# A change to a kernel

A Trainium2 kernel in raw Bass. Each change is traced through the code before it is run; then its result is given, and at the end why.

## The inputs

From the reference program:

~~~python
D_MODEL = 2048
BATCH = 1
SEQ = 256
DEPTH = 1
N_ATTN_HEADS = 8
ATTN_HEAD_DIM = 128
ATTN_WIDTH = N_ATTN_HEADS * ATTN_HEAD_DIM
Q_BLOCK = 128
LRU_WIDTH = D_MODEL // 2
LRU_BLOCKS = 8
LRU_BLOCK = LRU_WIDTH // LRU_BLOCKS
CONV_WIDTH = 4
LRU_C = 8.0
D_FF = ((8 * D_MODEL // 3 + 255) // 256) * 256
N_MOD = 9
EPS = 1e-6
IN_WIDTHS = (ATTN_WIDTH, ATTN_WIDTH, ATTN_WIDTH, LRU_WIDTH, LRU_WIDTH, D_MODEL, D_MODEL)
IN_TOTAL = sum(IN_WIDTHS)
IN_SPLITS = tuple(int(s) for s in np.cumsum(IN_WIDTHS)[:-1])
kernel_name = "hybrid_stickbreak_rglru_macaron_adaln"
_drawn_inputs = setup_inputs
def setup_inputs(seed: int = 0) -> dict:
    key = jax.random.key(seed)
    ks = jax.random.split(key, 24)
    f32 = jnp.float32
    def nrm(k, shape, std):
        return jax.random.normal(k, shape, f32) * std
    u = jax.random.uniform(ks[13], (DEPTH, LRU_WIDTH), f32, 0.9, 0.999)
    a0 = u ** (1.0 / LRU_C)
    lam = jnp.log(a0) - jnp.log1p(-a0)
    return {
        "x": nrm(ks[0], (BATCH, SEQ, D_MODEL), 1.0),
        "c": nrm(ks[1], (BATCH, D_MODEL), 1.0),
        "w_ada": nrm(ks[2], (DEPTH, D_MODEL, N_MOD * D_MODEL), 0.5 * D_MODEL ** -0.5),
        "b_ada": nrm(ks[3], (DEPTH, N_MOD * D_MODEL), 0.01),
        "norm_ffn1": 1.0 + nrm(ks[4], (DEPTH, D_MODEL), 0.01),
        "w_ffn1_in": nrm(ks[5], (DEPTH, D_MODEL, 2 * D_FF), D_MODEL ** -0.5),
        "w_ffn1_out": nrm(ks[6], (DEPTH, D_FF, D_MODEL), D_FF ** -0.5),
        "norm_mix": 1.0 + nrm(ks[7], (DEPTH, D_MODEL), 0.01),
        "w_in": nrm(ks[8], (DEPTH, D_MODEL, IN_TOTAL), D_MODEL ** -0.5),
        "conv_w": nrm(ks[9], (DEPTH, CONV_WIDTH, LRU_WIDTH), CONV_WIDTH ** -0.5),
        "conv_b": nrm(ks[10], (DEPTH, LRU_WIDTH), 0.01),
        "w_rg_gate": nrm(ks[11], (DEPTH, LRU_BLOCKS, LRU_BLOCK, LRU_BLOCK), LRU_BLOCK ** -0.5),
        "b_rg_gate": nrm(ks[12], (DEPTH, LRU_WIDTH), 0.01),
        "w_in_gate": nrm(ks[14], (DEPTH, LRU_BLOCKS, LRU_BLOCK, LRU_BLOCK), LRU_BLOCK ** -0.5),
        "b_in_gate": nrm(ks[15], (DEPTH, LRU_WIDTH), 0.01),
        "lru_lambda": lam,
        "w_branch_attn": nrm(ks[16], (DEPTH, ATTN_WIDTH, D_MODEL), ATTN_WIDTH ** -0.5),
        "w_branch_lru": nrm(ks[17], (DEPTH, LRU_WIDTH, D_MODEL), LRU_WIDTH ** -0.5),
        "w_out": nrm(ks[18], (DEPTH, D_MODEL, D_MODEL), D_MODEL ** -0.5),
        "norm_ffn2": 1.0 + nrm(ks[19], (DEPTH, D_MODEL), 0.01),
        "w_ffn2_in": nrm(ks[20], (DEPTH, D_MODEL, 2 * D_FF), D_MODEL ** -0.5),
        "w_ffn2_out": nrm(ks[21], (DEPTH, D_FF, D_MODEL), D_FF ** -0.5),
        "norm_final": 1.0 + nrm(ks[22], (D_MODEL,), 0.01),
    }
def setup_inputs(seed=0):
    import zlib
    import numpy as np
    out = dict(_drawn_inputs(seed))
    spreads = {}
    factors = {'b_ada': 5.525,
     'norm_ffn1': 8.0,
     'norm_mix': 8.0,
     'conv_b': 8.0,
     'w_rg_gate': 2.8,
     'b_rg_gate': 64.0,
     'b_in_gate': 59.212,
     'norm_ffn2': 56.606,
     'norm_final': 31.828}
    for name, (base, spread) in spreads.items():
        noise = np.random.default_rng([zlib.crc32(name.encode()), seed]).standard_normal(out[name].shape)
        drawn = base * np.exp(spread * noise) if base else spread * noise
        out[name] = __import__('jax').numpy.asarray(drawn.astype(out[name].dtype))
    for name, factor in factors.items():
        out[name] = (out[name] * factor).astype(out[name].dtype)
    return out
~~~

## The kernel

This version passes the check below. Parts that the changes do not touch are left out, as marked.

~~~python
from contextlib import ExitStack
import concourse.bass as bass
from concourse import mybir
ALU = mybir.AluOpType
ACT = mybir.ActivationFunctionType
AX = mybir.AxisListType
F32 = mybir.dt.float32
F32R = mybir.dt.float32r
BF16 = mybir.dt.bfloat16
P = 128
COLS = 512
RING = 4
JOB = 1024
MASKED = -1e30
def macaron_layer(nc, x, c, w_ada, b_ada, norm_ffn1, w_ffn1_in, w_ffn1_out, norm_mix, w_in,
                  conv_w, conv_b, w_rg_gate, b_rg_gate, w_in_gate, b_in_gate, lru_lambda,
                  w_branch_attn, w_branch_lru, w_out, norm_ffn2, w_ffn2_in, w_ffn2_out,
                  norm_final, out):
    D = x.shape[2]
    S = x.shape[1]
    TB = S // P
    KT = D // P
    FF = w_ffn1_out.shape[1]
    W = w_branch_attn.shape[1]
    HEADS = W // P
    TAPS = conv_w.shape[1]
    EPS = 1e-6
    SCALE = float(P) ** -0.5
    assert TB == 2 and KT == 16 and FF % COLS == 0 and HEADS == 8 and TAPS == 4
    IN_SUBS = KT // 2
    PAIRS = FF // COLS
    OUT_SUBS = FF // P // 2
    BR_SUBS = HEADS // 2
    N_OUT = D // COLS
    PROJ = 10
    GATES = 2 * N_OUT
    G_FFN = [0, 0]
    G_MIX = PAIRS * 2 * IN_SUBS + N_OUT * OUT_SUBS
    G_GATES = G_MIX + PROJ * IN_SUBS
    G_BR = G_GATES + GATES * IN_SUBS
    G_OUT = G_BR + N_OUT * 2 * BR_SUBS
    G_FFN[1] = G_OUT + N_OUT * IN_SUBS
    assert all(g % RING == 0 for g in (G_MIX, G_GATES, G_BR, G_OUT, G_FFN[1]))
    UNITS = KT
    JOBS = [(2, 0), (2, 1), (3, 0), (3, 1), (4, 0), (4, 1), (6, 0), (6, 1), (7, 0), (7, 1),
            (5, 0), (5, 1), (8, 0), (8, 1)]
    UNITS_BEFORE = N_OUT * UNITS
    HEAD_RING = 8
    LOOP_JOBS = (PAIRS - 3) // 2
    HEAD_CHUNKS = [(0, 6), (FF, 2), (COLS, 0)]
    HEAD_SUBS = 2 * len(HEAD_CHUNKS)
    LOAD_BEHIND = [[6, 8, 10, 12, 16, 18]] * (N_OUT - 1) + [[15, 15, 15, 15, 16, 16]]
    SPLIT_BEHIND = [[8, 10, 12, 14, 20, 22]] * (N_OUT - 1) + [[15, 15, 19, 19, 20, 20]]
    assert PAIRS % 2 == 1 and (HEAD_SUBS * N_OUT) % RING == 0
    def head_subs(behind, q, u):
        return [HEAD_SUBS * o + i for o in range(q + 1) if o < N_OUT
                for i, at in enumerate(behind[o]) if at == UNITS * (q - o) + u]
    def units_after(j, window):
        step = {32: 1.75, 24: 1.25}[window]
        return [u for u in range(UNITS) if int(u * step) == j]
    def job_col(job):
        mod, half = JOBS[job]
        return mod * D + half * JOB
    def subs(w):
        return w[0].rearrange("(s q p) n -> s p q n", q=2, p=P)
# ... lines 66 to 73 left out
    with ctx:
        def sb(name, shape, dt=F32):
            return ctx.enter_context(nc.sbuf_tensor(name, shape, dt))
        def sem(name):
            return ctx.enter_context(nc.semaphore(name))
# ... lines 79 to 88 left out
        ident = sb("ident", [P, P])
# ... lines 90 to 103 left out
        GAIN, SHIFT = [0, 2, 4], [1, 3, 5]
        mod_at = {1: 0, 0: 1, 4: 2, 3: 3, 7: 4, 6: 5}
        def region(*tensors):
            with ExitStack() as r:
                return [r.enter_context(nc.sbuf_tensor(n, s, d)) for n, s, d in tensors]
# ... lines 109 to 111 left out
        head_ring, head_acc, x_turned, xn_h = region(
            ("head_ring", [P, HEAD_RING, JOB], F32), ("head_acc", [P, 4, JOB], F32),
            ("x_turned", [P, KT, S], F32), ("xn_h", [P, TB, D], F32))
        xn, = region(("xn", [P, TB, D], F32))
# ... lines 116 to 128 left out
        ps = ctx.enter_context(nc.psum_tensor("ps", [P, 8, COLS], F32))
        w_gate_r = gate_row[:, 0:HEADS * P].rearrange("p (n d) -> p n d", n=HEADS)
        w_gate_i = gate_row[:, HEADS * P:].rearrange("p (n d) -> p n d", n=HEADS)
        A_NORM = [0, 16, 32]
        A_BIAS = {1: 48, 0: 64, 4: 80, 3: 96}
        B_TAP, B_CONVB, B_BR, B_BI, B_LAM = 0, 32, 40, 48, 56
        B_BIAS = {7: 64, 6: 80}
        SMALLS = len(A_NORM) + len(A_BIAS) + 5 + len(B_BIAS)
        def bias_cols(mod, half):
            t, at = (colA, A_BIAS[mod]) if mod in A_BIAS else (colB, B_BIAS[mod])
            return t[:, at + 8 * half:at + 8 * half + 8]
# ... lines 140 to 167 left out
        xn_ready = sem("xn_ready")
        xn_first = sem("xn_first")
        block_summed = sem("block_summed")
        xn_turned = sem("xn_turned")
        x_kept = sem("x_kept")
        y_ready = sem("y_ready")
# ... lines 174 to 207 left out
        T_FFN = [0, PAIRS + 8 + N_OUT]
        T_MIX = PAIRS
        T_BR = PAIRS + 8
        L_FFN = [0, PAIRS + N_OUT]
        L_BR = PAIRS
        R_FFN, R_OUT = [0, 2 * N_OUT], N_OUT
        job0_of = {"ffn_out": LOOP_JOBS, "proj": 8, "br": 11, "ffn2": 12}
        OUT_JOBS = 8 - LOOP_JOBS
        REST = (IN_SUBS + N_OUT * OUT_SUBS) // OUT_JOBS
        assert REST * OUT_JOBS == IN_SUBS + N_OUT * OUT_SUBS
        PIECES = IN_SUBS
        def y_space(q):
            return (stage, tm)[q // 2 % 2][:, (q % 2) * 2 * S:(q % 2 + 1) * 2 * S].rearrange("p (k s) -> p k s", s=S)
        def sqs(stage_no):
            return 8 * stage_no
        block = ctx.enter_context(nc.Block())
        @block.sync
        def _(sp_):
            def load_w(view, s, col, g, j, first=False):
                if not first:
                    sp_.wait_ge(lo_split, g - RING + 1)
                sp_.dma_start(w_raw[:, j % RING, :].rearrange("p (q n) -> p q n", q=2),
                              view[s, :, :, bass.ds(col, COLS)]).then_inc(w_landed[j % RING], 16)
            def load_unit(col, n, u, at=None):
                sp_.wait_ge(unit_added, n - 1)
                src = v_ada[:, u, bass.ds(col, JOB)] if at is None else \
                    v_ada[:, bass.ds(at, 1), bass.ds(col, JOB)].rearrange("p a n -> p (a n)")
                sp_.dma_start(ada_ring[:, u % 2, :], src).then_inc(ada_landed[u % 2], 16)
            def load_bias(job):
                mod, half = JOBS[job]
                sp_.dma_start(gate_row[0:1, half * JOB:(half + 1) * JOB],
                              v_bada[:, mod, half * JOB:(half + 1) * JOB]).then_inc(bias_landed, 16)
# ... lines 240 to 253 left out
            def head_weights(q, u):
                for g in head_subs(LOAD_BEHIND, q, u):
                    o, i = divmod(g, HEAD_SUBS)
                    load_w(v_ffn_in[0], 2 * o + i % 2, HEAD_CHUNKS[i // 2][0], g, g, first=(g < RING))
# ... lines 258 to 270 left out
            def ffn(f):
                g0 = G_FFN[f]
                if f == 0:
                    load_bias(0)
                    load_bias(1)
                else:
                    for j in range(IN_SUBS):
                        load_w(v_ffn_in[f], j, 0, g0 + j, j)
                    sp_.wait_ge(resid_added, TB * (R_OUT + N_OUT))
                    load_bias(12)
                    load_bias(13)
                    for j in range(2 * IN_SUBS):
                        load_w(v_ffn_in[f], j % IN_SUBS, (FF, COLS)[j // IN_SUBS], g0 + IN_SUBS + j, j)
                for j in range(2 * IN_SUBS):
                    load_w(v_ffn_in[f], j % IN_SUBS, (FF + COLS, 2 * COLS)[j // IN_SUBS],
                           g0 + 3 * IN_SUBS + j, j)
                def pairs(lo, hi, job0):
                    with sp_.Fori(lo, hi) as b:
                        for j in range(4 * IN_SUBS):
                            ch = j // IN_SUBS
                            col = b * (2 * COLS) + [FF + 2 * COLS, 3 * COLS, FF + 3 * COLS, 4 * COLS][ch]
                            load_w(v_ffn_in[f], j % IN_SUBS, col, g0 + 5 * IN_SUBS + b * (4 * IN_SUBS) + j, j)
                            if job0 is not None:
                                for u in units_after(j, 32):
                                    load_unit(b * JOB + job_col(job0), b * UNITS + UNITS_BEFORE + job0 * UNITS + u, u)
                if f == 0:
                    pairs(0, LOOP_JOBS, 0)
                else:
                    pairs(0, 2, job0_of["ffn2"])
                    pairs(2, LOOP_JOBS, None)
                g = g0 + IN_SUBS * (2 * PAIRS - 1)
                for i in range(IN_SUBS + N_OUT * OUT_SUBS):
                    if i < IN_SUBS:
                        load_w(v_ffn_in[f], i, FF + (PAIRS - 1) * COLS, g + i, i)
                    else:
                        n, j = divmod(i - IN_SUBS, OUT_SUBS)
                        load_w(v_ffn_out[f], j, n * COLS, g + i, i)
                    if f == 0:
                        job = job0_of["ffn_out"] + i // REST
                        for u in units_after(i % REST, REST):
                            load_unit(job_col(job), UNITS_BEFORE + job * UNITS + u, u)
            ffn(0)
            for ch in range(PROJ):
                for j in range(IN_SUBS):
                    i = ch * IN_SUBS + j
                    load_w(v_in, j, proj_col[ch], G_MIX + i, i)
                    if i == 2 * RING:
                        sp_.wait_ge(resid_added, TB * N_OUT)
                        for dst, src in ((w_gate_r, w_rg_gate), (w_gate_i, w_in_gate)):
                            sp_.dma_start(dst, src[0].rearrange("n c d -> c n d")).then_inc(lru_w_landed, 16)
                    for u in units_after((i - IN_SUBS) % 32, 32) if ch in range(1, 9) else ():
                        job = job0_of["proj"] + (i - IN_SUBS) // 32
# ... lines 323 to 359 left out
        def _(pool):
            n_step = [0]
            def step(ins):
                n_step[0] += 1
                ins.then_inc(pool_step, 1)
                pool.wait_ge(pool_step, n_step[0])
            step(pool.memset(ident[:, :], 0.0))
# ... lines 367 to 377 left out
            pool.wait_ge(consts_made, 6)
            pool.tensor_copy(ident_bf[:, :], ident[:, :]).then_inc(consts_made, 1)
            pool.memset(spare[:, 0:1], 0.0).then_inc(acc_free, 1)
            def finish_job(job):
# ... lines 382 to 385 left out
                if mod in (2, 5, 8):
                    row = gate_row[:, half * JOB:(half + 1) * JOB]
                    pool.wait_ge(bias_landed, 16 * (2 if mod == 2 else 4 if mod == 5 else 6))
                    step(pool.tensor_tensor(acc[0:1, :], acc[0:1, :], row[0:1, :], ALU.add))
                    pool.partition_all_reduce(row, acc[:, :], P, bass.bass_isa.ReduceOp.add).then_inc(acc_free, 1)
# ... lines 391 to 409 left out
            def fetch_head(h):
                pool.tensor_copy(q_one[:, :], q_t[:, bass.ds(h, 1), :].rearrange("p a s -> p (a s)")).then_inc(head_fetched, 1)
                pool.tensor_copy(v_one[:, :, :], v_tok[:, :, bass.ds(h * P, P)]).then_inc(head_fetched, 1)
# ... lines 413 to 425 left out
        def _(act):
            def round_hi(g, j, first=False):
                act.wait_ge(w_landed[j % RING], (g - j) * (16 // RING) + 16 * (j // RING + 1))
                if not first:
                    act.wait_ge(sub_multiplied, g - RING + 1)
                act.copy(w_hi[:, j % RING, :], w_raw[:, j % RING, :]).then_inc(hi_rounded, 1)
            def square(stage_no, i, t, n):
                if sqs(stage_no) + i:
                    act.wait_ge(squared, sqs(stage_no) + i)
                act.activation(tm[:, 0:COLS], resid[:, t, n * COLS:(n + 1) * COLS], ACT.Square,
                               accum_out=ssq[:, t, n:n + 1]).then_inc(squared, 1)
            def square_chunk(stage_no, n, r0):
                for t in range(TB):
                    act.wait_ge(resid_added, TB * (r0 + n) + t + 1)
                    square(stage_no, TB * n + t, t, n)
            def root(stage_no):
                act.wait_ge(ss_ready, stage_no + 1)
                act.activation(stat[:, 1, :], stat[:, 0, :], ACT.Sqrt, scale=1.0 / D, bias=eps[:, :]).then_inc(rms_ready, 1)
            def norm_piece(q, dst, blocks=range(TB)):
                cols = slice(q * 2 * P, (q + 1) * 2 * P)
                for t in blocks:
                    ins = act.activation(dst[:, t, cols], resid[:, t, cols], ACT.Copy, scale=stat[:, 2, t:t + 1])
                ins.then_inc(xn_ready, 1)
            def round_y(stage_no, q):
                act.wait_ge(y_ready, PIECES * stage_no + q + 1)
                act.copy(act_hi[:, 2 * q:2 * q + 2, :], y_space(q)).then_inc(y_hi, 1)
            def round_turned(dst, k, count):
                act.wait_ge(turned, count)
                act.copy(dst[:, bass.ds(k, 4), :], ps[:, 4:6, :].rearrange("p b (k s) -> p (b k) s", s=S)).then_inc(turn_hi, 1)
# ... lines 455 to 457 left out
                act.wait_ge(x_landed[t], 16)
                for n in range(4):
                    square(0, 4 * t + n, t, n)
            act.wait_ge(consts_made, 1)
            root(0)
            act.wait_ge(rstd_ready, 1)
            for q in range(PIECES + 1):
                if q < PIECES:
                    norm_piece(q, xn_h)
                if q:
                    act.wait_ge(xn_turned, q)
                    act.copy(x_turned[:, 2 * q - 2:2 * q, :],
                             ps[:, q - 1, :].rearrange("p (k s) -> p k s", s=S)).then_inc(x_kept, 1)
                if q % 2:
                    round_hi(q // 2, q // 2, first=True)
            act.wait_ge(x_kept, PIECES)
            for o in range(N_OUT):
                if o == 1:
                    act.wait_ge(lam_abs, 1)
                    act.activation(sp[:, 1, :], sp[:, 0, :], ACT.Exp, scale=-1.0).then_inc(lam_exp, 1)
                before_y = 2 if o == N_OUT - 1 else RING
                for i in range(before_y if o else 0):
                    round_hi(HEAD_SUBS * o + i, HEAD_SUBS * o + i)
                act.wait_ge(head_mods, o + 1)
                for q in (2 * o, 2 * o + 1):
                    if q >= 4:
                        act.wait_ge(y_lo, q - 3)
                    for k in range(2):
                        at = 2 * q + k
                        ins = act.activation(y_space(q)[:, k, :], x_turned[:, at, :], ACT.Identity,
                                             scale=mods[:, GAIN[0], at:at + 1], bias=mods[:, SHIFT[0], at:at + 1])
                    ins.then_inc(y_ready, 1)
                    round_y(0, q)
                for i in range(before_y, HEAD_SUBS):
                    round_hi(HEAD_SUBS * o + i, HEAD_SUBS * o + i)
            def ffn(f):
                g0, t0 = G_FFN[f], T_FFN[f]
                def silu(g, bank=0):
                    act.wait_ge(sub_multiplied, g)
                    act.activation(stage[:, :], ps[:, bank:bank + 2, :], ACT.Silu).then_inc(silu_done, 1)
                def pair(i, carried=False):
                    g = g0 + IN_SUBS + i * (2 * IN_SUBS)
                    for j in range(IN_SUBS):
                        round_hi(g + j, j)
                        if j == 2:
                            if carried:
                                act.wait_ge(tm_written, 1)
                            silu(g)
                        if carried and j == 4:
                            round_turned(hid_hi, 0, 1)
                    for j in range(IN_SUBS, 2 * IN_SUBS):
                        round_hi(g + j, j)
                        if j == IN_SUBS + 4:
                            round_turned(hid_hi, i * 4, t0 + 1 + i)
                if f == 0:
                    silu(HEAD_SUBS * N_OUT - 4, bank=HEAD_CHUNKS[0][1])
                else:
                    behind_norm(g0, R_OUT, 2)
                    pair(0)
                pair(1, carried=(f == 0))
                with act.Fori(2, PAIRS - 1) as i:
                    pair(i)
                g = g0 + IN_SUBS * (2 * PAIRS - 1)
                for j in range(IN_SUBS):
                    round_hi(g + j, j)
                    if j == 2:
                        silu(g)
                g += IN_SUBS
                for i in range(N_OUT * OUT_SUBS):
                    n, j = divmod(i, OUT_SUBS)
                    round_hi(g + i, i)
                    if i == 4:
                        round_turned(hid_hi, 4 * (PAIRS - 1), t0 + PAIRS)
                    if j == 3 and n:
                        square_chunk(1 if f == 0 else 3, n - 1, R_FFN[f])
            def last_chunk(r0, stage_no):
                act.activation(spare[:, 1:2], eps[:, :], ACT.Sqrt)
                square_chunk(stage_no, N_OUT - 1, r0)
                root(stage_no)
            def behind_norm(g, r0, stage_no):
                for j in range(RING - 1):
                    round_hi(g + j, j)
                last_chunk(r0, stage_no)
                act.wait_ge(rstd_ready, stage_no + 1)
                norm_piece(0, xn, blocks=(0,))
                norm_piece(1, xn)
                for q in range(PIECES):
                    round_y(stage_no, q)
                    if q + 2 < PIECES:
                        norm_piece(q + 2, xn)
                    if q == 1:
                        round_hi(g + RING - 1, RING - 1)
                for j in range(RING, IN_SUBS):
                    round_hi(g + j, j)
            ffn(0)
            def lru_gate(b):
                act.wait_ge(gates_summed, b + 1)
                bank = ps[:, 6 + b % 2, :]
                act.activation(lru_r[:, b, :], bank[:, 0:S], ACT.Sigmoid, bias=colB[:, B_BR + b:B_BR + b + 1])
                act.activation(lru_i[:, b, :], bank[:, S:2 * S], ACT.Sigmoid,
                               bias=colB[:, B_BI + b:B_BI + b + 1]).then_inc(gates_done, 1)
            def lru_decay(b):
                if b == 0:
                    act.wait_ge(gates_done, HEADS)
                act.activation(lru_t[:, b, :], lru_r[:, b, :], ACT.Tanh, scale=sp[:, 6, b:b + 1]).then_inc(decay_done, 1)
                act.activation(lru_r[:, b, :], lru_r[:, b, :], ACT.Exp, scale=sp[:, 7, b:b + 1]).then_inc(decay_done, 1)
            for ch in range(PROJ):
                for j in range(IN_SUBS):
# ... lines 566 to 568 left out
                    elif ch:
                        round_hi(G_MIX + i, i)
                    if ch == 9 and j == 2:
                        act.wait_ge(sub_multiplied, G_MIX + 9 * IN_SUBS)
                        act.copy(v_tok[:, :, 0:COLS], ps[:, 0:2, :]).then_inc(kept, 1)
                    if j == 4 and 1 <= ch <= 8:
                        d = (xr_t, gr_t, q_t, k_t)[(ch - 1) // 2][:, 4 * ((ch - 1) % 2):4 * ((ch - 1) % 2) + 4, :]
                        act.wait_ge(turned, T_MIX + ch)
                        act.activation(d, ps[:, 4:6, :].rearrange("p b (k s) -> p (b k) s", s=S),
                                       ACT.Gelu_apprx_tanh if ch in (3, 4) else ACT.Copy).then_inc(turn_kept, 1)
                    if ch == 4 and j >= RING:
                        lru_gate(j - RING)
                    if ch == 5 and j < RING:
                        lru_gate(j + RING)
                    if ch == 6:
                        lru_decay(j)
# ... lines 585 to 611 left out
            def keep_gate(cc, s):
                act.activation(sg_merge[:, bass.ds(cc, 1), :].rearrange("p a n -> p (a n)"),
                               ps[:, s:s + 2, :], ACT.Sigmoid).then_inc(kept, 1)
# ... lines 615 to 642 left out
        def _(dve):
            n_step = [0]
            def step(ins, wait=True):
                n_step[0] += 1
                ins.then_inc(dve_step, 1)
                if wait:
                    dve.wait_ge(dve_step, n_step[0])
            def split_lo(g, j):
                dve.wait_ge(hi_rounded, g + 1)
                dve.tensor_tensor(w_lo[:, j % RING, :], w_raw[:, j % RING, :],
                                  w_hi[:, j % RING, :].bitcast(F32), ALU.subtract).then_inc(lo_split, 1)
            def add_unit(n, u, dst, src, landed, count, jobs_before=None):
                dve.wait_ge(landed, count)
                if u == 0:
                    if jobs_before is not None:
                        dve.wait_ge(acc_free, jobs_before + 1)
                    dve.tensor_scalar(dst, src, ccol[:, 0:1], None, ALU.mult).then_inc(unit_added, 1)
                else:
                    dve.wait_ge(unit_added, n)
                    dve.scalar_tensor_tensor(out=dst, in0=src, scalar=ccol[:, u:u + 1], in1=dst,
                                             op0=ALU.mult, op1=ALU.add).then_inc(unit_added, 1)
            def job_unit(job, u):
                add_unit(job * UNITS + (UNITS_BEFORE + u), u, acc[:, :], ada_ring[:, u % 2, :],
                         ada_landed[u % 2], job * (16 * UNITS // 2) + 16 * (u // 2 + 1), jobs_before=job)
            def job_unit_at(job, b, u):
                dve.wait_ge(ada_landed[u % 2], b * 32 + 16 * (job * UNITS // 2 + u // 2 + 1))
                dve.wait_ge(unit_added, b * 4 + (UNITS_BEFORE + job * UNITS + u))
                dve.scalar_tensor_tensor(out=acc[:, :], in0=ada_ring[:, u % 2, :], scalar=ccol[:, bass.ds(b * 4 + u, 1)],
                                         in1=acc[:, :], op0=ALU.mult, op1=ALU.add).then_inc(unit_added, 1)
            def sum_squares(stage_no):
                dve.wait_ge(squared, sqs(stage_no + 1))
                dve.tensor_reduce(stat[:, 0, :], ssq[:, :, :], AX.X, ALU.add).then_inc(ss_ready, 1)
            def rstd(stage_no):
                dve.wait_ge(rms_ready, stage_no + 1)
                dve.reciprocal(stat[:, 2, :], stat[:, 1, :]).then_inc(rstd_ready, 1)
            def y_piece(stage_no, q):
                if q >= 4:
                    dve.wait_ge(y_lo, PIECES * stage_no + q - 3)
                src = ps[:, q, :].rearrange("p (k s) -> p k s", s=S)
                dve.wait_ge(xn_turned, PIECES * stage_no + q + 1)
                for k in range(2):
                    ins = dve.tensor_scalar(y_space(q)[:, k, :], src[:, k, :],
                                            mods[:, GAIN[stage_no], 2 * q + k:2 * q + k + 1],
                                            mods[:, SHIFT[stage_no], 2 * q + k:2 * q + k + 1], ALU.mult, ALU.add)
                ins.then_inc(y_ready, 1)
            def y_low(stage_no, q):
                dve.wait_ge(y_hi, PIECES * stage_no + q + 1)
                dve.tensor_tensor(act_lo[:, 2 * q:2 * q + 2, :], y_space(q),
                                  act_hi[:, 2 * q:2 * q + 2, :].bitcast(F32), ALU.subtract).then_inc(y_lo, 1)
            def split_turned(hi, lo, k, count):
                dve.wait_ge(turn_hi, count)
                dve.tensor_tensor(lo[:, bass.ds(k, 4), :], ps[:, 4:6, :].rearrange("p b (k s) -> p (b k) s", s=S),
                                  hi[:, bass.ds(k, 4), :].bitcast(F32), ALU.subtract).then_inc(turn_lo, 1)
            def add_resid(n, g_end, half, stage_no=None):
                for t in range(TB):
                    if t == 0 and stage_no:
                        dve.wait_ge(block_summed, stage_no)
                    elif t == 0 or stage_no:
                        dve.wait_ge(sub_multiplied, g_end)
                    prod = stage[:, t * COLS:(t + 1) * COLS]
                    r = resid[:, t, n * COLS:(n + 1) * COLS]
                    step(dve.scalar_tensor_tensor(out=prod, in0=ps[:, 2 * (n % 2) + t, :], scalar=half,
                                                  in1=gate_row[:, n * COLS:(n + 1) * COLS],
                                                  op0=ALU.mult, op1=ALU.mult))
                    dve.tensor_tensor(r, r, prod, ALU.add).then_inc(resid_added, 1)
            def columns():
                dve.wait_ge(rows_turned, 1)
                step(dve.tensor_copy(colA[:, :], ps[:, 0, 0:112]), wait=False)
                step(dve.tensor_copy(colB[:, :], ps[:, 0, 128:224]))
                dve.memset(sp[:, 2, :], 0.0).then_inc(cols_ready, 1)
                lam = colB[:, B_LAM:B_LAM + HEADS]
                dve.scalar_tensor_tensor(out=sp[:, 0, :], in0=lam, scalar=-1.0, in1=lam,
                                         op0=ALU.mult, op1=ALU.max).then_inc(lam_abs, 1)
            def decay_rates():
# ... lines 717 to 729 left out
                step(dve.scalar_tensor_tensor(out=pw, in0=pw, scalar=2.0, in1=q_, op0=ALU.mult, op1=ALU.add))
                step(dve.tensor_scalar(sp[:, 6, :], pw, 8.0, None, ALU.mult), wait=False)
                step(dve.tensor_scalar(sp[:, 7, :], pw, -8.0, None, ALU.mult))
            def head_cols(o):
                dve.wait_ge(job_summed, o + 1)
                shift, gain = (mods[:, m, 4 * o:4 * o + 4] for m in (SHIFT[0], GAIN[0]))
                bias = {mod: bias_cols(mod, o // 2)[:, 4 * (o % 2):4 * (o % 2) + 4] for mod in (0, 1)}
                step(dve.tensor_tensor(gain, ps[:, 4, 8 * o + 4:8 * o + 8], bias[1], ALU.add), wait=False)
                step(dve.tensor_tensor(shift, ps[:, 4, 8 * o:8 * o + 4], bias[0], ALU.add))
                dve.scalar_tensor_tensor(out=gain, in0=gain, scalar=1.0, in1=colA[:, A_NORM[0] + 4 * o:A_NORM[0] + 4 * o + 4],
                                         op0=ALU.add, op1=ALU.mult).then_inc(head_mods, 1)
# ... lines 741 to 765 left out
            def ffn(f):
                g0, t0, l0 = G_FFN[f], T_FFN[f], L_FFN[f]
                def product(g, count):
                    dve.wait_ge(silu_done, count)
                    dve.wait_ge(sub_multiplied, g)
                    dve.tensor_tensor(tm[:, :].rearrange("p (t n) -> p t n", t=TB), ps[:, 2:4, :],
                                      stage[:, :].rearrange("p (t n) -> p t n", t=TB), ALU.mult).then_inc(tm_written, 1)
                def pair(i, j, carried=False):
                    g = g0 + IN_SUBS + i * (2 * IN_SUBS)
                    split_lo(g + j, j)
                    if carried and j == 1:
                        product(HEAD_SUBS * N_OUT - 2, 1)
                    if carried and j == 5:
                        split_turned(hid_hi, hid_lo, 0, 1)
                    if j == IN_SUBS + 2:
                        product(g + IN_SUBS, PAIRS * f + 1 + i)
                    if j == IN_SUBS + 4:
                        split_turned(hid_hi, hid_lo, i * 4, l0 + 1 + i)
                def pairs(lo, hi, job0):
                    with dve.Fori(lo, hi) as b:
                        for j in range(4 * IN_SUBS):
                            pair(b * 2 + (2 + j // (2 * IN_SUBS)), j % (2 * IN_SUBS))
                            if job0 is not None:
                                for u in units_after(j, 32):
                                    job_unit(b + job0, u)
                if f:
                    behind_norm(g0, 1.0, 2)
                    for j in range(2 * IN_SUBS):
                        pair(0, j)
                for j in range(2 * IN_SUBS):
                    pair(1, j, carried=(f == 0))
                if f == 0:
                    pairs(0, LOOP_JOBS, 0)
                else:
                    pairs(0, 2, job0_of["ffn2"])
                    pairs(2, LOOP_JOBS, None)
                def rest_units(i):
                    if f == 0:
                        for u in units_after(i % REST, REST):
                            job_unit(job0_of["ffn_out"] + i // REST, u)
                g = g0 + IN_SUBS * (2 * PAIRS - 1)
                for j in range(IN_SUBS):
                    split_lo(g + j, j)
                    rest_units(j)
                g += IN_SUBS
                for i in range(N_OUT * OUT_SUBS):
                    n, j = divmod(i, OUT_SUBS)
                    split_lo(g + i, i)
                    if i == 2:
                        product(g, PAIRS * (f + 1))
                    if i == 4:
                        split_turned(hid_hi, hid_lo, 4 * (PAIRS - 1), l0 + PAIRS)
                    if j == 2 and n:
                        if n == 1:
                            dve.wait_ge(mods_made, 2 if f == 0 else len(JOBS))
                        add_resid(n - 1, g + n * OUT_SUBS, 0.5)
                    rest_units(IN_SUBS + i)
            def behind_norm(g, half, stage_no):
                for j in range(RING - 1):
                    split_lo(g + j, j)
                add_resid(N_OUT - 1, g, half, stage_no)
                sum_squares(stage_no)
                rstd(stage_no)
                dve.wait_ge(rstd_ready, stage_no + 1)
                dve.tensor_scalar(xn[:, 1, 0:2 * P], resid[:, 1, 0:2 * P], stat[:, 2, 1:2], None,
                                  ALU.mult).then_inc(xn_first, 1)
                dve.wait_ge(mods_made, (6, 10)[stage_no - 1])
                for q in range(PIECES + 1):
                    if q < PIECES:
                        y_piece(stage_no, q)
                    if q:
                        y_low(stage_no, q - 1)
                    if q == 3:
                        split_lo(g + RING - 1, RING - 1)
                for j in range(RING, IN_SUBS):
                    split_lo(g + j, j)
            ffn(0)
            def conv(b0):
                dve.wait_ge(turn_kept, 1 + b0 // 4)
                for tap in range(TAPS - 1, -1, -1):
                    back = TAPS - 1 - tap
                    for b in range(b0, b0 + 4):
                        w = colB[:, B_TAP + tap * HEADS + b:B_TAP + tap * HEADS + b + 1]
                        if back == 0:
                            ins = dve.tensor_scalar(xc[:, b, :], xr_t[:, b, :], w, colB[:, B_CONVB + b:B_CONVB + b + 1],
                                                    ALU.mult, ALU.add)
                        else:
                            ins = dve.scalar_tensor_tensor(out=xc[:, b, back:S], in0=xr_t[:, b, 0:S - back], scalar=w,
                                                           in1=xc[:, b, back:S], op0=ALU.mult, op1=ALU.add)
                        if b == b0 + 3 and tap == 0:
                            ins.then_inc(conv_done, 1)
                        else:
                            step(ins, wait=(b == b0 + 3))
            def root_arg(b0):
                t, a, d = (v[:, b0:b0 + 4, :].rearrange("p b s -> p (b s)") for v in (lru_t, lru_r, xc))
                dve.wait_ge(decay_done, 2 * (b0 + 4))
                step(dve.tensor_tensor(d, a, a, ALU.mult))
                dve.scalar_tensor_tensor(out=t, in0=d, scalar=1.0, in1=t, op0=ALU.add, op1=ALU.mult).then_inc(root_in, 1)
            def recur(b):
                if b == 0:
                    dve.wait_ge(root_done, 1)
                step(dve.tensor_tensor(lru_i[:, b, :], lru_t[:, b, :], lru_i[:, b, :], ALU.mult))
                step(dve.tensor_tensor_scan(xc[:, b, :], lru_r[:, b, :], lru_i[:, b, :], 0.0, ALU.mult, ALU.add))
                dve.tensor_tensor(lru_t[:, b, :], xc[:, b, :], gr_t[:, b, :], ALU.mult).then_inc(ylru_ready, 1)
            def ylru_low(b0, count):
                dve.wait_ge(ylru_hi_done, count)
                dve.tensor_tensor(ylru_lo[:, b0:b0 + 4, :], lru_t[:, b0:b0 + 4, :],
                                  ylru_hi[:, b0:b0 + 4, :].bitcast(F32), ALU.subtract).then_inc(ylru_lo_done, 1)
            for ch in range(PROJ):
                for j in range(IN_SUBS):
# ... lines 876 to 895 left out
                    for u in units_after((i - IN_SUBS) % 32, 32) if ch in range(1, 9) else ():
                        job_unit(job0_of["proj"] + (i - IN_SUBS) // 32, u)
            def gate_chunk(cc, g, first=False, b=None, half=0):
                for j in range(IN_SUBS):
                    split_lo(g + j, j)
# ... lines 901 to 925 left out
            def merge_attn(n, g):
                dve.wait_ge(kept, 10)
                dve.wait_ge(sub_multiplied, g)
                dve.tensor_tensor(stage[:, :].rearrange("p (t n) -> p t n", t=TB), ps[:, 0:2, :],
                                  sg_merge[:, bass.ds(n, 1), :].rearrange("p a (t n) -> p (a t) n", t=TB),
                                  ALU.mult).then_inc(attn_merged, 1)
            def merge_lru(n, g):
                dve.wait_ge(sub_multiplied, g)
                dve.tensor_tensor(tm[:, :].rearrange("p (t n) -> p t n", t=TB), ps[:, 2:4, :],
                                  sg_merge[:, bass.ds(n + N_OUT, 1), :].rearrange("p a (t n) -> p (a t) n", t=TB),
                                  ALU.mult).then_inc(lru_merged, 1)
                dve.wait_ge(lru_merged, n + 1)
                dve.tensor_tensor(tm[:, :], tm[:, :], stage[:, :], ALU.add).then_inc(tm_written, 1)
# ... lines 939 to 982 left out
        def _(pe):
            def multiply(g, j, s, k, hi, lo, start, stop, halfway=False):
                pe.wait_ge(lo_split, g + 1)
                for t in range(TB):
                    for q in range(2):
                        w_h = w_hi[:, j % RING, q * COLS:(q + 1) * COLS]
                        w_l = w_lo[:, j % RING, q * COLS:(q + 1) * COLS]
                        x_h, x_l = (a[:, k + q, t * P:(t + 1) * P] for a in (hi, lo))
                        o = ps[:, s + t, :]
                        pe.matmul(o, x_h, w_h, start=(start and q == 0), stop=False)
                        pe.matmul(o, x_h, w_l, start=False, stop=False)
                        ins = pe.matmul(o, x_l, w_h, start=False, stop=(stop and q == 1))
                    if halfway and t == 0:
                        ins.then_inc(block_summed, 1)
                ins.then_inc(sub_multiplied, 1)
            def turn(src, bank, done, count=1):
                for k in range(4):
                    for t in range(TB):
                        at = k * S + t * P
                        ins = pe.transpose(ps[:, bank + at // COLS, at % COLS:at % COLS + P],
                                           src[:, t * COLS + k * P:t * COLS + (k + 1) * P], ident[:, :])
                ins.then_inc(done, count)
            def turn_xn(stage_no, src):
                for q in range(PIECES):
                    pe.wait_ge(xn_ready, PIECES * stage_no + q + 1)
                    if stage_no and q == 0:
                        pe.wait_ge(xn_first, stage_no)
                    for k in range(2):
                        for t in range(TB):
                            ins = pe.transpose(ps[:, q, k * S + t * P:k * S + (t + 1) * P],
                                               src[:, t, (2 * q + k) * P:(2 * q + k + 1) * P], ident[:, :])
                    ins.then_inc(xn_turned, 1)
            def first_chunk(g, stage_no, inner=None):
                for j in range(IN_SUBS):
                    pe.wait_ge(y_lo, PIECES * stage_no + j + 1)
                    multiply(g + j, j, 0, 2 * j, act_hi, act_lo, j == 0, j == IN_SUBS - 1)
            pe.wait_ge(consts_made, 2)
            turn_xn(0, xn_h)
            pe.wait_ge(x_kept, 1)
            pe.wait_ge(small_landed, 16 * SMALLS)
            pe.transpose(ps[:, 0, 0:112], rowsA, ident[0:112, 0:112])
            pe.transpose(ps[:, 0, 128:224], rowsB, ident[0:96, 0:96]).then_inc(rows_turned, 1)
            pe.wait_ge(x_kept, PIECES)
            pe.wait_ge(cols_ready, 1)
            for o in range(N_OUT):
                pe.wait_ge(unit_added, (o + 1) * UNITS)
                for b in range(8):
                    ins = pe.matmul(ps[:, 4, 8 * o + b:8 * o + b + 1], head_acc[:, o, b * P:(b + 1) * P],
                                    ones[:, :], start=True, stop=True)
                ins.then_inc(job_summed, 1)
                for i in range(HEAD_SUBS):
                    g, k = HEAD_SUBS * o + i, 2 * o + i % 2
                    if i < 2:
                        pe.wait_ge(y_lo, k + 1)
                    multiply(g, g, HEAD_CHUNKS[i // 2][1], 2 * k, act_hi, act_lo, k == 0, k == PIECES - 1)
            def ffn(f):
                g0, t0, l0 = G_FFN[f], T_FFN[f], L_FFN[f]
                def pair(i, carried=False):
                    g = g0 + IN_SUBS + i * (2 * IN_SUBS)
                    if carried:
                        pe.wait_ge(tm_written, 1)
                    for j in range(IN_SUBS):
                        multiply(g + j, j, 2, 2 * j, act_hi, act_lo, j == 0, j == IN_SUBS - 1)
                        if carried and j == 0:
                            turn(tm, 4, turned)
                    pe.wait_ge(silu_done, PAIRS * f + 1 + i)
                    for j in range(IN_SUBS):
                        multiply(g + IN_SUBS + j, j, 0, 2 * j, act_hi, act_lo, j == 0, j == IN_SUBS - 1)
                        if j == 1:
                            pe.wait_ge(tm_written, t0 + 1 + i)
                            turn(tm, 4, turned)
                if f:
                    turn_xn(2, xn)
                    first_chunk(g0, 2)
                    pair(0)
                pair(1, carried=(f == 0))
                with pe.Fori(2, PAIRS - 1) as i:
                    pair(i)
                g = g0 + IN_SUBS * (2 * PAIRS - 1)
                for j in range(IN_SUBS):
                    multiply(g + j, j, 2, 2 * j, act_hi, act_lo, j == 0, j == IN_SUBS - 1)
                g += IN_SUBS
                for i in range(N_OUT * OUT_SUBS):
                    n, j = divmod(i, OUT_SUBS)
                    if i == 0:
                        pe.wait_ge(silu_done, PAIRS * (f + 1))
                        pe.wait_ge(turn_lo, l0 + PAIRS - 1)
                    if j == 0 and n >= 2:
                        pe.wait_ge(resid_added, TB * (R_FFN[f] + n - 1))
                    if i == OUT_SUBS - 2:
                        pe.wait_ge(turn_lo, l0 + PAIRS)
                    multiply(g + i, i, 2 * (n % 2), 2 * j, hid_hi, hid_lo, j == 0, j == OUT_SUBS - 1,
                             halfway=(i == N_OUT * OUT_SUBS - 1))
                    if i == 1:
                        pe.wait_ge(tm_written, t0 + PAIRS)
                        turn(tm, 4, turned)
            ffn(0)
            turn_xn(1, xn)
            first_chunk(G_MIX, 1)
            for ch in range(1, PROJ):
                for j in range(IN_SUBS):
                    i = ch * IN_SUBS + j
                    multiply(G_MIX + i, i, 2 * (ch % 2), 2 * j, act_hi, act_lo, j == 0, j == IN_SUBS - 1)
                    if j == 1 and ch <= 8:
                        pe.wait_ge(tm_written, T_MIX + ch)
                        if ch > 1:
                            pe.wait_ge(turn_kept, ch - 1)
                        turn(tm, 4, turned)
                    if ch == 4:
                        if j == 0:
# ... lines 1093 to 1100 left out
            def gate_chunk(cc, g, s):
                pe.wait_ge(kept, cc + 1)
                for j in range(IN_SUBS):
# ... lines 1104 to 1111 left out
                    if j == 3:
                        pe.wait_ge(weights_ready, cc + 1)
                        for b in range(3):
                            ins = pe.transpose(ps[:, 4, b * P:(b + 1) * P], tm[:, COLS + b * P:COLS + (b + 1) * P], ident[:, :])
                        ins.then_inc(weights_turned, 1)
                    if j == 5:
                        pe.wait_ge(weights_kept, cc + 1)
# ... lines 1119 to 1159 left out
_INS = ["x", "c", "w_ada", "b_ada", "norm_ffn1", "w_ffn1_in", "w_ffn1_out", "norm_mix", "w_in",
        "conv_w", "conv_b", "w_rg_gate", "b_rg_gate", "w_in_gate", "b_in_gate", "lru_lambda",
        "w_branch_attn", "w_branch_lru", "w_out", "norm_ffn2", "w_ffn2_in", "w_ffn2_out", "norm_final"]
def kernel(**inputs):
# ... lines 1164 to 1169 left out
    for name in _INS:
        a = _np.ascontiguousarray(inputs[name])
        arrays[f"in_{name}_dram"] = a
        args.append(nc.dram_tensor(f"in_{name}_dram", a.shape, _mybir.dt.from_np(a.dtype), kind="ExternalInput").ap())
    shape = _np.asarray(inputs["x"]).shape
    args.append(nc.dram_tensor("out_0_dram", shape, _mybir.dt.float32, kind="ExternalOutput").ap())
# ... lines 1176 to 1179 left out
~~~

## The check

Each version is built for the chip and then run in the instruction-level simulator with its race detector on. The run must end, and the outputs must be finite and agree with the reference within bounds. A version can fail by a data race, a semaphore race, a deadlock, NaN or inf, wrong values, a read of memory that it has not written, or a refusal by the build. The simulator fills memory that was never written with NaN and refuses most reads of bytes that still belong to an earlier tile. The race detector takes semaphore waits and drains, with what follows from them, as order. Queue order serves between TensorE's matmuls and transposes, except in the row-tile case below; on another engine it does not order a compute instruction's write after an earlier compute instruction's read, whatever the distance. It also counts as data races, when nothing orders them, two engines on one PSUM bank and 32-partition quadrant, reads included; two matmuls from different row tiles of one tiling mode into one bank and quadrant; and two Pool instructions in which different Q7 cores both read or both write the same 16 partitions, the cores being counted from each operand's start partition. A wait on an engine's compute instruction covers its earlier compute instructions. Most reads of SBUF or PSUM bytes last written under another tensor's name are refused, padding included.

## Change 1, to the kernel above

~~~diff
--- before.py
+++ after.py
@@ -467,7 +467,7 @@
                 if q:
                     act.wait_ge(xn_turned, q)
                     act.copy(x_turned[:, 2 * q - 2:2 * q, :],
-                             ps[:, q - 1, :].rearrange("p (k s) -> p k s", s=S)).then_inc(x_kept, 1)
+                             ps[:, 4 + (q - 1) % 4, :].rearrange("p (k s) -> p k s", s=S)).then_inc(x_kept, 1)
                 if q % 2:
                     round_hi(q // 2, q // 2, first=True)
             act.wait_ge(x_kept, PIECES)
@@ -547,8 +547,9 @@
                         norm_piece(q + 2, xn)
                     if q == 1:
                         round_hi(g + RING - 1, RING - 1)
-                for j in range(RING, IN_SUBS):
-                    round_hi(g + j, j)
+                    if q > RING:
+                        round_hi(g + q - 1, q - 1)
+                round_hi(g + IN_SUBS - 1, IN_SUBS - 1)
             ffn(0)
             def lru_gate(b):
                 act.wait_ge(gates_summed, b + 1)
@@ -678,7 +679,7 @@
             def y_piece(stage_no, q):
                 if q >= 4:
                     dve.wait_ge(y_lo, PIECES * stage_no + q - 3)
-                src = ps[:, q, :].rearrange("p (k s) -> p k s", s=S)
+                src = ps[:, 4 + q % 4, :].rearrange("p (k s) -> p k s", s=S)
                 dve.wait_ge(xn_turned, PIECES * stage_no + q + 1)
                 for k in range(2):
                     ins = dve.tensor_scalar(y_space(q)[:, k, :], src[:, k, :],
@@ -837,8 +838,8 @@
                         y_low(stage_no, q - 1)
                     if q == 3:
                         split_lo(g + RING - 1, RING - 1)
-                for j in range(RING, IN_SUBS):
-                    split_lo(g + j, j)
+                    if q > RING:
+                        split_lo(g + q - 1, q - 1)
             ffn(0)
             def conv(b0):
                 dve.wait_ge(turn_kept, 1 + b0 // 4)
@@ -1002,23 +1003,29 @@
                         ins = pe.transpose(ps[:, bank + at // COLS, at % COLS:at % COLS + P],
                                            src[:, t * COLS + k * P:t * COLS + (k + 1) * P], ident[:, :])
                 ins.then_inc(done, count)
-            def turn_xn(stage_no, src):
-                for q in range(PIECES):
-                    pe.wait_ge(xn_ready, PIECES * stage_no + q + 1)
-                    if stage_no and q == 0:
-                        pe.wait_ge(xn_first, stage_no)
-                    for k in range(2):
-                        for t in range(TB):
-                            ins = pe.transpose(ps[:, q, k * S + t * P:k * S + (t + 1) * P],
-                                               src[:, t, (2 * q + k) * P:(2 * q + k + 1) * P], ident[:, :])
-                    ins.then_inc(xn_turned, 1)
-            def first_chunk(g, stage_no, inner=None):
+            def turn_xn(stage_no, q, src):
+                pe.wait_ge(xn_ready, PIECES * stage_no + q + 1)
+                if stage_no and q == 0:
+                    pe.wait_ge(xn_first, stage_no)
+                if q >= 4:
+                    pe.wait_ge(y_ready if stage_no else x_kept, PIECES * stage_no + q - 3)
+                for k in range(2):
+                    for t in range(TB):
+                        ins = pe.transpose(ps[:, 4 + q % 4, k * S + t * P:k * S + (t + 1) * P],
+                                           src[:, t, (2 * q + k) * P:(2 * q + k + 1) * P], ident[:, :])
+                ins.then_inc(xn_turned, 1)
+            def first_chunk(g, stage_no):
+                ahead = 3
+                for q in range(ahead):
+                    turn_xn(stage_no, q, xn)
                 for j in range(IN_SUBS):
                     pe.wait_ge(y_lo, PIECES * stage_no + j + 1)
                     multiply(g + j, j, 0, 2 * j, act_hi, act_lo, j == 0, j == IN_SUBS - 1)
+                    if j + ahead < PIECES:
+                        turn_xn(stage_no, j + ahead, xn)
             pe.wait_ge(consts_made, 2)
-            turn_xn(0, xn_h)
-            pe.wait_ge(x_kept, 1)
+            for q in range(PIECES):
+                turn_xn(0, q, xn_h)
             pe.wait_ge(small_landed, 16 * SMALLS)
             pe.transpose(ps[:, 0, 0:112], rowsA, ident[0:112, 0:112])
             pe.transpose(ps[:, 0, 128:224], rowsB, ident[0:96, 0:96]).then_inc(rows_turned, 1)
@@ -1052,7 +1059,6 @@
                             pe.wait_ge(tm_written, t0 + 1 + i)
                             turn(tm, 4, turned)
                 if f:
-                    turn_xn(2, xn)
                     first_chunk(g0, 2)
                     pair(0)
                 pair(1, carried=(f == 0))
@@ -1077,7 +1083,6 @@
                         pe.wait_ge(tm_written, t0 + PAIRS)
                         turn(tm, 4, turned)
             ffn(0)
-            turn_xn(1, xn)
             first_chunk(G_MIX, 1)
             for ch in range(1, PROJ):
                 for j in range(IN_SUBS):
~~~

### Trace

**Step 1. Hunks in order.**
- H1, ACT stage 0: the `x_turned` copy reads bank `4 + (q - 1) % 4` instead of `q - 1`.
- H2, ACT `behind_norm`: `round_hi` for subs 4 to 6 moves into the q loop (`q > RING`), and sub 7 follows the loop.
- H3, DVE `y_piece`: source bank becomes `4 + q % 4`.
- H4, DVE `behind_norm`: `split_lo` for subs 4 to 7 moves into the loop, at q = 5 to 8.
- H5, PE: `turn_xn` handles one piece in banks 4 to 7, with a new wait on `y_ready` or `x_kept` when q >= 4. `first_chunk` turns three pieces ahead, then one after each multiply. `pe.wait_ge(x_kept, 1)` goes.
- H6 and H7: the separate `turn_xn(2, xn)` and `turn_xn(1, xn)` calls go, since `first_chunk` now does them.

**Step 2. Stage 0 banks (H1, H5).** Piece q is written to bank 4 + q % 4: pieces 0 and 4 share bank 4, and 3 and 7 share bank 7. ACT at loop index q copies piece q - 1 from 4 + (q - 1) % 4, after `act.wait_ge(xn_turned, q)`, so write and read agree. Does piece 4 overwrite piece 0 too soon? PE waits for `x_kept` >= 4 - 3 = 1, which the copy of piece 0 raises. Piece 7 waits for 4, the copy of piece 3. Each reuse is ordered.

Can it lock? Turn 4 needs `xn_ready` 5, given at ACT q = 4 before that trip's wait for `xn_turned` 4. ACT reaches q = 4 having needed only turns 0 to 2. The last trip, q = 8, needs turn 7, which needs norm 7 (trip 7) and `x_kept` 4 (trip 4). No cycle.

**Step 3. The removed `x_kept` 1 wait.** It protected bank 0, which held piece 0 and then receives the rows transposes. Bank 0 now holds no piece, and turn 7 has waited for `x_kept` 4 on the same queue anyway. `small_landed` is still awaited. The head matmuls into bank 4 come after `pe.wait_ge(x_kept, PIECES)`, which covers the last ACT reads of banks 4 to 7. Head multiplies into bank 0 follow `cols_ready`, which comes after DVE has read bank 0. Nothing is exposed.

**Step 4. Bank hand-over at stages 1 and 2.** Do old readers of banks 4 to 7 still run when turn 0 enters bank 4? Turn 0 waits for `xn_ready` 8·stage + 1 (ACT's first `norm_piece`, after `last_chunk`) and `xn_first` (DVE, after the last `add_resid`, `sum_squares` and `rstd`). A wait on an engine's compute instruction covers its earlier compute instructions, so all earlier ACT and DVE reads of PSUM are finished. The Trainium skill's PSUM page leaves only those two engines as readers. Banks 4 to 7 are therefore free, and so are 0 to 3, including the `add_resid` reads of banks 2 and 3 for n = 3.

**Step 5. Reuse inside the stage.** `y_piece` q reads bank 4 + q % 4 after `xn_turned` 8·stage + q + 1. Turn 4 of stage 1 waits for `y_ready` 9. Stage 0 left 8, so 9 means DVE finished piece 0. Turn 7 waits for 12, piece 3. Stage 2 uses 17 to 20. The increment sits on the second `tensor_scalar`, which covers the first. `y_ready` is raised by ACT in stage 0 and DVE later, but stage 0's increments are long finished, so no mixed count can meet the wait. The collision of PE with DVE on one bank is closed by `pe.wait_ge(y_ready if stage_no else x_kept, ...)`.

**Step 6. Accumulation in banks 0 and 1 between transposes.** Could a transpose clear the bits of the open group? The skill's PSUM page says that a clear covers only the bank holding the output. Transposes go to 4 to 7 and the group is in 0 and 1. Partial sums survive. All operands span 128 partitions, so no row-tile pair arises.

**Step 7. Deadlock, run by hand, with g as the base.** Before the q loop, DVE splits subs 0 to 2, and ACT rounds 0 to 2 and norms 0 and 1.
- PE: turns 0 and 1; turn 2 needs norm 2, at ACT q = 0 after `round_y` 0, which needs only `y_piece` 0 and so turn 0. Good.
- DVE q = 1 makes `y_lo` 1, and multiply 0 runs (`lo_split` g+1). Then turn 3 needs norm 3 at ACT q = 1.
- ACT q = 1 also rounds sub 3: that slot was freed by sub g-1, already multiplied.
- DVE q = 2 makes `y_lo` 2; multiply 1, then turn 4 (`y_ready` piece 0, norm 4 at ACT q = 2, after `y_piece` 2 from turn 2).
- DVE q = 3: `y_piece` 3 from turn 3, `y_low` 2, split 3. Multiply 2 runs, then turn 5 (`y_piece` 1; norm 5 at ACT q = 3).
- DVE q = 4: `y_piece` 4 from turn 4, `y_low` 3. Multiply 3, then turn 6 (norm 6 at ACT q = 4).
- DVE q = 5: `y_piece` 5 from turn 5, `y_low` 4, then split 4, which needs ACT's round of sub 4. ACT q = 5: `round_y` 5 is ready, norm 7, then round 4 needs `sub_multiplied` g+1 and a load gated by `lo_split` g+1. All done. Multiply 4 follows, then turn 7.
- DVE q = 6: `y_piece` 6 from turn 6; split 5 needs ACT q = 6, whose `round_y` 6 has its input. Multiply 5 follows.
- DVE q = 7: `y_piece` 7 from turn 7; split 6 needs ACT q = 7, which needs `y_piece` 7, issued before it.
- DVE q = 8: `y_low` 7; split 7 needs ACT's last `round_hi`, with `sub_multiplied` g+4. Done.

The chain closes with no cycle.

**Step 8. Indices of the moved subs.** ACT q = 5, 6, 7 gives subs 4, 5, 6, plus 7 after the loop. DVE q = 5 to 8 gives 4 to 7. Both are in order, so `hi_rounded` and `lo_split` counts keep their meaning. Slot 0 of `w_hi` is rewritten by sub 4 after multiply 0; `w_lo` follows through `hi_rounded`.

**Step 9. Later life of `xn`.** `xn` is read later now, up to turn 7 behind multiply 4. Might an overlaid tensor be written first? DVE's work after its loop follows `y_piece` 7, which waited for turn 7; ACT's follows `round_y` 7. SP may pass `lo_split` g+5 earlier than before: its visible writes go to `w_raw`, `ada_ring` and `gate_row`. All three are already live around the `xn` phase (`gate_row` is read by `add_resid`, and the rings feed `ffn`). Lines 116 to 128 with the overlays are left out, so their addresses are not checked.

**Step 10. `act_hi` and `act_lo`.** `round_y` q writes columns 2q and 2q+1 while PE multiplies column pairs j with `y_lo` j+1 met. Columns are disjoint. Earlier PE reads are covered by `xn_turned`, raised after them on PE.

**Step 11. After the chunk.** Multiply 7 waits for `y_lo` of piece 7, so every `y_piece` read is past before `turn(tm, 4, ...)` reuses banks 4 and 5, and before later users of 6 and 7. The `inner` parameter had no visible caller.

**Step 12. Weighing.** No fault was found. The riskiest new access is turn q >= 4 writing a bank that DVE has just read, closed by the `y_ready` wait with count 8·stage + q - 3. The remaining doubt is the hidden overlay lines. The forecast is a pass.

Verdict before the run: it passes the check (chance of passing: 92 in 100).

### Result

The version passed the check.

## Why change 1 passed

A near version deadlocked:

~~~text
DeadlockException: Deadlock detected!
simulate(): machine quiescent with 39 timeline(s) still parked — deadlock:
  core 0 I-1001: parked on SemWait { wait: SyncWait { sync_type: semaphore, id: 123, ant_name: Some("lo_split"), wait_mode: sem_ge_imm, wait_value: Some(269), wait_reg: None }, receive_overhead_ns: 0 }
  core 0 I-2741: parked on SemWait { wait: SyncWait { sync_type: semaphore, id: 125, ant_name: Some("unit_added"), wait_mode: sem_ge_imm, wait_value: Some(208), wait_reg: None }, receive_overhead_ns: 8 }
[cut]
~~~

From that version to this one:

~~~diff
--- before.py
+++ after.py
@@ -548,6 +548,7 @@
                     if q == 1:
                         round_hi(g + RING - 1, RING - 1)
-                for j in range(RING, IN_SUBS):
-                    round_hi(g + j, j)
+                    if q > RING:
+                        round_hi(g + q - 1, q - 1)
+                round_hi(g + IN_SUBS - 1, IN_SUBS - 1)
             ffn(0)
             def lru_gate(b):
@@ -838,6 +839,6 @@
                     if q == 3:
                         split_lo(g + RING - 1, RING - 1)
-                for j in range(RING, IN_SUBS):
-                    split_lo(g + j, j)
+                    if q > RING:
+                        split_lo(g + q - 1, q - 1)
             ffn(0)
             def conv(b0):
~~~

The place most easily broken is `first_chunk`. PE now issues turn 7 only after multiply 4 (`j + ahead < PIECES`, `ahead = 3`), and multiply 4 waits for `lo_split` g+5, the split of sub 4.

In the near version DVE made that split after its q loop, and ACT made `round_hi` of sub 4 after its own loop. DVE's loop must first pass `y_piece` 7, which waits for turn 7. ACT's must first pass `round_y` 7, which waits for `y_piece` 7. So multiply 4 waits for split 4, split 4 for turn 7, and turn 7 for multiply 4.

The message fits. G_MIX is 11·16 + 4·22 = 264, so `lo_split` 269 is the split of sub 4 at the first mix chunk. Both PE's multiply 4 and SP's load of sub 8 (272 - 4 + 1) wait for that value, and the message does not name the engine. The parked `unit_added` 208 is likely a consequence.

This version's `if q > RING:` puts `split_lo(g + q - 1, q - 1)` in trip 5 on DVE and `round_hi` of sub 4 in trip 5 on ACT. Trip 5 needs no turn past turn 5, which is behind multiply 2. Bank reuse is held by the `y_ready` and `x_kept` waits.

The deciding rule comes from the code: in-order queues and semaphore counts.

The trace in hindsight. The forecast was right. Step 7 decided it: sub 4 is split in DVE's trip 5, after `y_piece` 5 but before `y_piece` 7, so multiply 4 and then turn 7 can follow. Step 5's counts hold: turns 4 to 7 wait for `y_ready` 9 to 12 in stage 1 and 17 to 20 in stage 2. Step 9 left the `xn` overlay open because the allocation lines are left out; the pass settles that for the simulator's check, not for the chip.

To carry over. When transposes are interleaved behind the matmuls of a chunk, check that each operand split a matmul waits for is issued, on every engine that makes it, before that engine waits for a transpose queued behind that matmul.
